# A change to a kernel

A Trainium2 kernel in raw Bass for eight cores. Each change is traced through the code before it is run; then its result is given, and at the end why.

## The inputs

From the reference program:

~~~python
D_MODEL = 1024
BATCH = 8
SEQ = 2048
DEPTH = 2
N_META = 16
BLOCK = 128
META_PAD = BLOCK - N_META
HEAD_DIM = 64
ROPE_THETA = 10000.0
NORM_EPS = 1e-6
NEG_INF = -1e30
SWA_HEADS = D_MODEL // (2 * HEAD_DIM)
SWA_KV_HEADS = SWA_HEADS // 4
SWA_GROUP = SWA_HEADS // SWA_KV_HEADS
SWA_WINDOW = 128
SWA_WIDTH = SWA_HEADS * HEAD_DIM
SWA_KV_WIDTH = SWA_KV_HEADS * HEAD_DIM
CONV_CHANNELS = D_MODEL // 2
CONV_WIDTH = 31
CONV_LN_EPS = 1e-5
SB_HEADS = D_MODEL // HEAD_DIM
SB_WIDTH = SB_HEADS * HEAD_DIM
AB_SPLITS = (SWA_WIDTH, SWA_KV_WIDTH, SWA_KV_WIDTH, SWA_WIDTH, 2 * CONV_CHANNELS, CONV_CHANNELS)
AB_IN = sum(AB_SPLITS)
AB_MIX = SWA_WIDTH + CONV_CHANNELS
SB_SPLITS = (SB_WIDTH, SB_WIDTH, SB_WIDTH, SB_WIDTH)
SB_IN = sum(SB_SPLITS)
N_EVEN = (DEPTH + 1) // 2
N_ODD = DEPTH // 2
def setup_inputs(seed: int = 0) -> dict:
    key = jax.random.key(seed)
    ks = jax.random.split(key, 16)
    f32 = jnp.float32
    nrm = lambda k, s: jax.random.normal(k, s, dtype=f32)
    return {
        "x": nrm(ks[0], (BATCH, SEQ, D_MODEL)),
        "meta_tokens": nrm(ks[1], (N_META, D_MODEL)),
        "ab_pre_norm": 1.0 + 0.05 * nrm(ks[2], (N_EVEN, D_MODEL)),
        "ab_w_in": nrm(ks[3], (N_EVEN, D_MODEL, AB_IN)) * D_MODEL ** -0.5,
        "ab_sinks": nrm(ks[4], (N_EVEN, SWA_HEADS)),
        "ab_conv_w": nrm(ks[5], (N_EVEN, CONV_WIDTH, CONV_CHANNELS)) * CONV_WIDTH ** -0.5,
        "ab_conv_b": 0.02 * nrm(ks[6], (N_EVEN, CONV_CHANNELS)),
        "ab_conv_ln_g": 1.0 + 0.05 * nrm(ks[7], (N_EVEN, CONV_CHANNELS)),
        "ab_conv_ln_b": 0.02 * nrm(ks[8], (N_EVEN, CONV_CHANNELS)),
        "ab_w_pw2": nrm(ks[9], (N_EVEN, CONV_CHANNELS, CONV_CHANNELS)) * CONV_CHANNELS ** -0.5,
        "ab_w_out": nrm(ks[10], (N_EVEN, AB_MIX, D_MODEL)) * AB_MIX ** -0.5,
        "ab_post_norm": 1.0 + 0.05 * nrm(ks[11], (N_EVEN, D_MODEL)),
        "sb_pre_norm": 1.0 + 0.05 * nrm(ks[12], (N_ODD, D_MODEL)),
        "sb_w_in": nrm(ks[13], (N_ODD, D_MODEL, SB_IN)) * D_MODEL ** -0.5,
        "sb_w_out": nrm(ks[14], (N_ODD, SB_WIDTH, D_MODEL)) * SB_WIDTH ** -0.5,
        "sb_post_norm": 1.0 + 0.05 * nrm(ks[15], (N_ODD, D_MODEL)),
    }
~~~

## The kernel

This version passes the check below. Parts that the changes do not touch are left out, as marked.

~~~python
import numpy as np
from contextlib import ExitStack
import concourse.bass as bass
import concourse.mybir as mybir
from concourse.bass_utils import run_bass_kernel_spmd
F32 = mybir.dt.float32
BF16 = mybir.dt.bfloat16
AF = mybir.ActivationFunctionType
ALU = mybir.AluOpType
D = 1024
T = 2176
NB = 17
PAD = 112
SEQ = 2048
NEG = -240000.0
NEG_SB = -30000.0
NOC = 22
W0C = NOC * 128
EPS = 1e-6
C_K, C_V, C_Q, C_GLU, C_GA, C_GB = 0, 1, 2, 6, 14, 18
W0_PARTS = [(0, 2), (2, 6), (6, 10), (10, 14), (14, 18), (18, 22)]
K_ID, K_TRI, K_COMP, K_ONES, K_ONE, K_ID32 = 0, 128, 256, 384, 512, 576
K_SBM = 608
NCB = K_SBM + 512
D_L0M = NCB
NCD = NCB + 256
V_GPRE0, V_GPRE1, V_CW, V_CB, V_LNG, V_LNB = 0, 8, 16, 16 + 128, 16 + 132, 16 + 136
V_META1, V_META0, V_SINK = 156, 157, 158
NVEC = 162
R_GPOST0, R_GPOST1 = 0, 1024
NROW = 2048
class Engine:
    def __init__(self, e):
        self.e = e
        self.seen = {}
    def wait_ge(self, sem, value):
        if value > self.seen.get(sem.name, 0):
            self.seen[sem.name] = value
            self.e.wait_ge(sem, value)
class Arena:
    def __init__(self, ap, nwords):
        self.ap = ap
        self.n = nwords
        self.off = 0
    def f32(self, n):
        assert self.off + n <= self.n, ('SBUF arena overflow', self.off, n, self.n)
        a = self.ap[:, self.off:self.off + n]
        self.off += n
        return a
    def bf16(self, n):
        w = (n + 1) // 2
        return self.f32(w).bitcast(BF16)
    def mark(self):
        return self.off
    def reset(self, m):
        self.off = m
CH = [(0, 4), (4, 4), (8, 4), (12, 3), (15, 2)]
NCH = len(CH)
NT = [1, 2] + [3] * 15
SC = [sum(NT[:n]) for n in range(NB + 1)]
CHUNK_OF = [c for c, (_, nb) in enumerate(CH) for _ in range(nb)]
LAST_MAIN = NCH - 2
def lo_of(c):
    return PAD if c == 0 else 0
def slot_conv(c):
    return 3 * CH[c][1]
def slot_ln(c):
    return 3 * CH[c][1] + 4
def slot_pw(c):
    return 3 * CH[c][1] + 8
def slot_out(c):
    return 3 * CH[c][1] + 12
STEPS = [(j, m) for j in range(8) for m in range(j + 1, -1, -1)]
NS = len(STEPS)
CARRY = [sum(1 for _, m in STEPS[:i] if m > 0) for i in range(NS + 1)]
GROUPS = ([('g', n) for n in range(3)] + [('q', n) for n in range(3)] + [('k', n) for n in range(3)] + [('v', m) for m in range(7)]
          + [('v', 7), ('g', 3), ('q', 3), ('k', 3), ('k', 4), ('v', 8)])
NG = len(GROUPS)
NEARLY = 16
UNITS = [(k, hf) for k, (kind, n) in enumerate(GROUPS) for hf in ((0, 1) if kind in 'gq' or (kind == 'k' and n < 4) else (2,))]
UNIT0 = 2
GATES_EV = 18
def col0(i):
    j, m = STEPS[i]
    return 128 if m == j + 1 else 0
def carried(g):
    return CARRY[NS] * (g // NS) + CARRY[g % NS]
def blocks_of(k):
    kind, n = GROUPS[k]
    return {'g': 4 * n + 5, 'q': 4 * n + 5, 'k': min(4 * n + 4, NB), 'v': min(2 * n + 2, NB)}[kind]
def nslots(it):
    if it < 0:
        return 30
    return slot_out(it) + 2 * CH[it][1] if it < NCH else 11
# ... lines 95 to 122 left out
MAIN = {it: main_items(it) for it in range(-1, NCH + 1)}
def ahead(it, s, d):
    return [i for kind, i in (MAIN[it][s + d] if s + d < len(MAIN[it]) else []) if kind == 'T']
def in_slot(it, s, kind, i):
    return 0 <= s < len(MAIN[it]) and (kind, i) in MAIN[it][s]
def out_blocks(it, s):
    found = []
    for c, t in ((it - 1, s + nslots(it - 1)), (it, s)):
        if 0 <= c < NCH:
            for k in range(CH[c][1]):
                off = t - slot_out(c) - 2 * k
                if 0 <= off <= 9:
                    found.append((c, k, off))
    return found
OUT_BANKS = [(6, 7), (2, 3), (4, 5), (6, 7)]
ITS = [(it, s) for it in range(-1, NCH + 1) for s in range(nslots(it))]
MAIN_BANK = {}
for _it, _s in ITS:
    for _k, _off in [(k, off) for c, k, off in out_blocks(_it, _s) if off == 6]:
        MAIN_BANK[_it, _s, 'T1', _k] = len(MAIN_BANK) % 2
    for _kind, _i in MAIN[_it][_s]:
        MAIN_BANK[_it, _s, _kind, _i] = len(MAIN_BANK) % 2
def build():
    nc = bass.Bass('TRN2', target_bir_lowering=False, dynamic_dma_scratch_size=4096)
    dt = lambda name, shape, kind='ExternalInput': nc.dram_tensor(name, shape, F32, kind=kind).ap()
# ... lines 148 to 160 left out
    x1d = nc.dram_tensor('x1d', [3, 128, 8, 512], BF16, kind='Internal').ap()
    w0_r = w0_d.rearrange('(k p) n -> p k n', p=128)
    rope3 = rope_d.rearrange('p (k n) -> p k n', k=2)
    with ExitStack() as st:
        NW = 56220
        arena_t = st.enter_context(nc.sbuf_tensor('arena', [128, NW], F32))
        ps = st.enter_context(nc.psum_tensor('ps', [128, 4096], F32))
        A = Arena(arena_t, NW)
        def sem(name):
            return st.enter_context(nc.semaphore(name))
        def bank(i):
            return ps[:, i * 512:(i + 1) * 512]
        def bankbf(i):
            return ps[:, i * 512:(i + 1) * 512].bitcast(BF16)
        cst = A.bf16(NCB)
        vecs = A.f32(NVEC)
        rows = A.f32(D)
# ... lines 178 to 180 left out
        ors = A.f32(33)
# ... lines 182 to 234 left out
        mixT1 = A.bf16(8 * SEQ).rearrange('p (k n) -> p k n', k=8)
        qT1s.append(A.bf16(SEQ))
        kT1s.append(A.bf16(9 * 256).rearrange('p (m r k) -> p m r k', m=9, r=2))
        v1s.append(A.bf16(9 * 256).rearrange('p (m r d) -> p m r d', m=9, r=2))
        gT1 = A.bf16(SEQ)
        e_sb = [A.f32(1024).rearrange('p (s r q) -> p s r q', s=2, r=2) for _ in range(4)]
        sx = [A.f32(512).rearrange('p (s q) -> p s q', s=2) for _ in range(2)]
        sp = [A.bf16(512).rearrange('p (s q) -> p s q', s=2) for _ in range(2)]
        a_sb = [A.bf16(1024).rearrange('p (s r q) -> p s r q', s=2, r=2) for _ in range(3)]
        wout1 = A.bf16(8 * D).rearrange('p (k n) -> p k n', k=8)
        hr1 = [A.f32(D) for _ in range(4)]
        ptmp1 = [A.f32(512) for _ in range(2)]
        junk1 = A.bf16(D)
        d_cst, d_mask, d_vecs, d_rows, d_cs = sem('d_cst'), sem('d_mask'), sem('d_vecs'), sem('d_rows'), sem('d_cs')
        d_w0 = [sem('d_w0_%d' % i) for i in range(len(W0_PARTS))]
        d_wpw2, d_wout0, d_wout1, d_out = sem('d_wpw2'), sem('d_wout0'), sem('d_wout1'), sem('d_out')
        d_w1 = [sem('d_w1_%d' % i) for i in range(2)]
        d_xin = [sem('d_xin%d' % i) for i in range(2)]
        d_hl = [sem('d_hl%d' % i) for i in range(3)]
        d_hs = [sem('d_hs%d' % i) for i in range(3)]
        d_us = sem('d_us')
        d_x1s = [sem('d_x1s%d' % i) for i in range(2)]
        d_x1l = [sem('d_x1l%d' % i) for i in range(3)]
        d_hr = [sem('d_hr%d' % i) for i in range(4)]
# ... lines 259 to 266 left out
                                                           sem('s_ln'), sem('s_r'), sem('s_mixa'))
        s_cv, s_y, s_st, s_mean, s_msq, s_var, s_lnv, s_rstd, s_zc, s_z = (
            sem('s_cv'), sem('s_y'), sem('s_st'), sem('s_mean'), sem('s_msq'), sem('s_var'), sem('s_lnv'), sem('s_rstd'),
            sem('s_zc'), sem('s_z'))
        s_cact, s_pw, s_mixc = sem('s_cact'), sem('s_pw'), sem('s_mixc')
        s_op, s_osq, s_oss, s_ome, s_ors, s_oe, s_hadd = (sem('s_op'), sem('s_osq'), sem('s_oss'), sem('s_ome'), sem('s_ors'),
                                                          sem('s_oe'), sem('s_hadd'))
        s_sq1, s_me1, s_rs1, s_xs1, s_xT1, s_xn1 = (sem('s_sq1'), sem('s_me1'), sem('s_rs1'), sem('s_xs1'), sem('s_xT1'),
                                                    sem('s_xn1'))
        s_pj, s_ev, s_gate = sem('s_pj'), sem('s_ev'), sem('s_gate')
        s_pad = sem('s_pad')
        s_z1, s_e, s_t, s_s, s_sp, s_P, s_cy, s_X, s_a, s_o, s_mix = (
            sem('s_z1'), sem('s_e'), sem('s_t'), sem('s_s'), sem('s_sp'), sem('s_P'), sem('s_cy'), sem('s_X'), sem('s_a'),
            sem('s_o'), sem('s_mix'))
        def dims(c):
            b0, nb = CH[c]
            return b0, nb, lo_of(c), nb * 128
        def sync_program(e):
            sp_ = Engine(e)
            def load_x(b):
                if b == 0:
                    sp_.wait_ge(s_zx, 1)
                    e.dma_start(out=xin[0][PAD:128, :], in_=meta_d).then_inc(d_xin[0], 16)
                elif b < NB:
                    sp_.wait_ge(s_xs, b - 1)
                    e.dma_start(out=xin[b % 2], in_=x_d[(b - 1) * 128:b * 128, :]).then_inc(d_xin[b % 2], 16)
            def load_residual(b):
                if b == 0:
                    sp_.wait_ge(s_zh, 1)
                    e.dma_start(out=hres[0][PAD:128, :], in_=meta_d).then_inc(d_hl[0], 16)
                else:
                    sp_.wait_ge(s_xs1, b - 2)
                    sp_.wait_ge(d_hs[b % 3], 16 * (b // 3))
                    e.dma_start(out=hres[b % 3], in_=x_d[(b - 1) * 128:b * 128, :]).then_inc(d_hl[b % 3], 16)
            def load_tables(c):
                b0, nb, lo, nt = dims(c)
                sp_.wait_ge(s_rope, 5 * c)
                e.dma_start(out=cs[:, :, 0:nt], in_=rope3[:, :, b0 * 128:b0 * 128 + nt]).then_inc(d_cs, 16)
            def shift_copies(c):
                b0, nb, lo, nt = dims(c)
                sp_.wait_ge(s_u, 4 * c + 4)
                sp_.wait_ge(s_halo, c + 1)
                sp_.wait_ge(s_cv, 4 * c)
                for s in range(4):
                    for q in range(4):
                        e.dma_start(out=ustack[32 * s:32 * s + 32, q:16:4, 0:nt - lo + 28],
                                    in_=ubuf[32 * q:32 * q + 32, :, s:s + nt - lo + 28]).then_inc(d_us, 16)
# ... lines 314 to 316 left out
            load_tables(0)
            e.dma_start(out=rows, in_=rows_d[:, R_GPOST0:R_GPOST0 + D]).then_inc(d_rows, 16)
            for it, s in ITS:
                for b in ahead(it, s, 0):
# ... lines 321 to 325 left out
                for c, k, off in out_blocks(it, s):
# ... lines 327 to 329 left out
                    if off == 3:
                        sp_.wait_ge(s_hadd, 2 * b + 2)
                        e.dma_start(out=hd[b * 128:(b + 1) * 128, :], in_=hres[b % 3]).then_inc(d_hs[b % 3], 16)
                    if off == 7 and b < 12:
                        sp_.wait_ge(s_xn1, b + 1)
                        e.dma_start(out=x1d[b // 4][:, :, b % 4 * 128:b % 4 * 128 + 128],
                                    in_=x1s[b % 2].rearrange('p (k n) -> p k n', k=8)).then_inc(d_x1s[b % 2], 16)
                if (it, s) == (NCH - 1, 0):
                    sp_.wait_ge(s_pgb, 4 * NCH)
                    sp_.wait_ge(d_x1s[0], 16 * 6)
                    sp_.wait_ge(d_x1s[1], 16 * 6)
                    for t in range(3):
                        e.dma_start(out=xnT1[:, :, 512 * t:512 * t + 512], in_=x1d[t]).then_inc(d_x1l[t], 16)
            sp_.wait_ge(s_oe, 2 * NB)
            e.dma_start(out=rows, in_=rows_d[:, R_GPOST1:R_GPOST1 + D]).then_inc(d_rows, 16)
            sp_.wait_ge(s_xn1, NB)
            for i in range(3):
                sp_.wait_ge(d_hs[i], 16 * len(range(i, NB, 3)))
            for b in range(1, NB + 4):
                if b >= 5:
                    sp_.wait_ge(s_hadd, 2 * NB + 2 * (b - 4))
                    e.dma_start(out=out_d[(b - 5) * 128:(b - 4) * 128, :], in_=hr1[b % 4]).then_inc(d_out, 16)
                if b < NB:
                    if b >= 5:
                        sp_.wait_ge(d_out, 16 * (b - 4))
                    e.dma_start(out=hr1[b % 4], in_=hd[b * 128:(b + 1) * 128, :]).then_inc(d_hr[b % 4], 16)
            sp_.wait_ge(d_out, 16 * (NB - 1))
        def pool_program(e):
            po = Engine(e)
            e.dma_start(out=cst, in_=cst_d[:, 0:NCB]).then_inc(d_cst, 16)
# ... lines 360 to 367 left out
            e.dma_start(out=wout0, in_=wout0_d.rearrange('(k p) n -> p k n', p=128)).then_inc(d_wout0, 16)
            po.wait_ge(s_mh, 1)
            def inverse_rms(b):
                po.wait_ge(s_sq, b + 1)
                e.tensor_scalar(out=rs0[:, b:b + 1], in0=ss0[:, b:b + 1], scalar1=EPS, scalar2=None, op0=ALU.add).then_inc(s_me, 1)
                po.wait_ge(s_me, b + 1)
                e.tensor_tensor(out=rs0[:, b:b + 1], in0=rs0[:, b:b + 1], in1=mhalf, op=ALU.pow).then_inc(s_rs, 1)
            def inverse_rms_out(n):
                po.wait_ge(s_osq, 2 * n + 2)
                e.tensor_tensor(out=osum[:, n:n + 1], in0=ostat[:, 2 * n:2 * n + 1], in1=ostat[:, 2 * n + 1:2 * n + 2],
                                op=ALU.add).then_inc(s_oss, 1)
                po.wait_ge(s_oss, n + 1)
                e.tensor_scalar(out=osum[:, n:n + 1], in0=osum[:, n:n + 1], scalar1=EPS, scalar2=None, op0=ALU.add).then_inc(s_ome, 1)
                po.wait_ge(s_ome, n + 1)
                e.tensor_tensor(out=ors[:, n:n + 1], in0=osum[:, n:n + 1], in1=mhalf, op=ALU.pow).then_inc(s_ors, 1)
            def mix_attention(n):
                c = CHUNK_OF[n]
                b0, nb, lo, nt = dims(c)
                q0 = lo if n == 0 else 0
                w = 128 - q0
                bi = n - b0
                po.wait_ge(s_og, n + 1)
                po.wait_ge(s_r, n + 1)
                po.wait_ge(s_op, 2 * b0)
                e.tensor_tensor(out=mixT[:, 0:4, bi * 128 + q0:bi * 128 + 128],
                                in0=og[:, 0:4 * w].rearrange('p (i q) -> p i q', i=4),
                                in1=den[:, 0:4 * w].rearrange('p (i q) -> p i q', i=4), op=ALU.mult).then_inc(s_mixa, 1)
            inverse_rms(0)
            inverse_rms(1)
            for it, s in ITS:
# ... lines 398 to 407 left out
                for c, k, off in out_blocks(it, s):
# ... lines 409 to 411 left out
                    if off == 2:
                        for half in range(2):
                            po.wait_ge(d_hl[b % 3], 16 * (b // 3 + 1))
                            po.wait_ge(s_oe, 2 * b + half + 1)
                            hs = hres[b % 3][:, half * 512:half * 512 + 512]
                            e.tensor_tensor(out=hs, in0=hs, in1=ptmp[half], op=ALU.add).then_inc(s_hadd, 1)
                    if off == 4:
                        po.wait_ge(s_sq1, b + 1)
                        e.tensor_scalar(out=rs1[:, b:b + 1], in0=ss1[:, b:b + 1], scalar1=EPS, scalar2=None,
                                        op0=ALU.add).then_inc(s_me1, 1)
                        po.wait_ge(s_me1, b + 1)
                        e.tensor_tensor(out=rs1[:, b:b + 1], in0=rs1[:, b:b + 1], in1=mhalf, op=ALU.pow).then_inc(s_rs1, 1)
                for kind, i in MAIN[it][s]:
                    c = it + 1
                    if kind in 'kq':
                        b0, nb, lo, nt = dims(c)
                        r = 5 * c + (0 if kind == 'k' else i + 1)
                        po.wait_ge(s_rope, r + 1)
                        if kind == 'k':
                            dst = kT[:, b0 * 128 + lo:b0 * 128 + nt]
                        else:
                            po.wait_ge(s_sc, SC[CH[c - 2][0] + CH[c - 2][1]] if c >= 2 else 0)
                            dst = qTs[c % 2][:, i, lo:nt]
                        e.tensor_tensor(out=dst, in0=ropeA[:, 0:nt - lo], in1=ropeB[:, 0:nt - lo], op=ALU.add).then_inc(s_radd, 1)
                for b in ahead(it, s, 2):
                    inverse_rms(b)
                if (it, s) == (NCH - 1, 0):
                    po.wait_ge(s_pgb, 4 * NCH)
                    po.wait_ge(s_xs, NB)
                    for c in range(2):
                        e.dma_start(out=w1b[c], in_=w1_d[c].rearrange('(k p) n -> p k n', p=128)).then_inc(d_w1[c % 2], 16)
                    e.memset(kT1s[0][:, 8, :, 64:128], 0.0).then_inc(s_pad, 1)
                    e.memset(v1s[0][:, 8, :, :], 0.0).then_inc(s_pad, 1)
            po.wait_ge(s_xn1, NB)
            po.wait_ge(s_hadd, 2 * NB)
            e.memset(kT1s[1][:, 8, :, 64:128], 0.0).then_inc(s_pad, 1)
            e.memset(v1s[1][:, 8, :, :], 0.0).then_inc(s_pad, 1)
            for i in range(3):
                po.wait_ge(d_hs[i], 16 * len(range(i, NB, 3)))
            e.dma_start(out=wout1, in_=wout1_d.rearrange('(k p) n -> p k n', p=128)).then_inc(d_wout1, 16)
            def pair_sum(g):
                c0 = col0(g % NS)
                po.wait_ge(s_t, g + 1)
                po.wait_ge(s_sp, g - 1)
                e.tensor_tensor(out=sx[g % 2][:, :, c0:256], in0=e_sb[g % 4][:, :, 0, c0:256], in1=e_sb[g % 4][:, :, 1, c0:256],
                                op=ALU.add).then_inc(s_s, 1)
            for g in range(8 * NS):
                pair_sum(g)
                if g % NS == UNIT0 + len(UNITS) and g // NS < 6:
                    c = g // NS + 2
                    po.wait_ge(s_pj, NG * c)
                    e.dma_start(out=w1b[c % 2], in_=w1_d[c].rearrange('(k p) n -> p k n', p=128)).then_inc(d_w1[c % 2], 16)
            for b in range(1, NB):
                inverse_rms_out(NB + b - 1)
                for half in range(2):
                    po.wait_ge(d_hr[b % 4], 16 * ((b - 1) // 4 + 1))
                    po.wait_ge(s_oe, 2 * (NB + b - 1) + half + 1)
                    hs = hr1[b % 4][:, half * 512:(half + 1) * 512]
                    e.tensor_tensor(out=hs, in0=hs, in1=ptmp1[half], op=ALU.add).then_inc(s_hadd, 1)
        def pe_program(e):
            pe = Engine(e)
            freed = []
            def rotate():
                if len(freed) >= 2:
                    s, v = freed[-2]
                    pe.wait_ge(s, v)
                return len(freed) % 2
            def transposes(src, bk):
                for kc in range(8):
                    m_ = e.transpose(out=bankbf(bk)[:, kc * 128:(kc + 1) * 128], in_=src[:, kc * 128:(kc + 1) * 128], identity=ident)
                return m_
            def proj(c, bk, oc):
                b0, nb, lo, nt = dims(c)
                pe.wait_ge(s_xn, b0 + nb)
                for i, (a, z) in enumerate(W0_PARTS):
                    if a <= oc < z:
                        pe.wait_ge(d_w0[i], 16)
                for kc in range(8):
                    m_ = e.matmul(out=bank(bk)[:, 0:nt - lo], lhsT=w0[:, kc, oc * 128:(oc + 1) * 128],
                                  rhs=xnTs[c % 2][:, kc, lo:nt], start=kc == 0, stop=kc == 7)
                return m_
# ... lines 493 to 583 left out
            def statistics(c, i):
                lo, nt = dims(c)[2:]
                pe.wait_ge(s_y, 8 * c + 2 * i + 2)
                if i == 0:
                    n = CH[c][0] + CH[c][1]
                    pe.wait_ge(s_den, n)
                    pe.wait_ge(s_og, n)
                e.matmul(out=bank(6)[:, 0:nt - lo], lhsT=ones512, rhs=ybf[i % 2][:, 0:nt - lo], start=i == 0, stop=i == 3)
                e.matmul(out=bank(7)[:, 0:nt - lo], lhsT=ones512, rhs=ysq[i % 2][:, 0:nt - lo], start=i == 0,
                         stop=i == 3).then_inc(s_st, 1)
            def convolution(c, i):
                b0, nb, lo, nt = dims(c)
                pe.wait_ge(d_us, 256 * (c + 1))
                pe.wait_ge(s_cw, 16)
                pe.wait_ge(s_p, SC[b0 + nb])
                for t in range(8):
                    for q in range(4):
                        m_ = e.matmul(out=bank(2 + i)[32 * q:32 * q + 32, 0:nt - lo], lhsT=cw[:, 4 * i + q, t, :],
                                      rhs=ustack[:, 4 * i + q, 4 * t:4 * t + nt - lo], start=t == 0, stop=t == 7,
                                      skip_group_check=True)
                m_.then_inc(s_cv, 1)
            def second_pointwise(c, oc):
                lo, nt = dims(c)[2:]
                pe.wait_ge(d_wpw2, 16)
                pe.wait_ge(s_zc, 4 * c + 4)
                for kc in range(4):
                    pe.wait_ge(s_cact, 4 * c + kc + 1)
                    m_ = e.matmul(out=bank(2 + oc)[:, 0:nt - lo], lhsT=wpw2[:, kc, oc * 128:(oc + 1) * 128], rhs=cact[:, kc, 0:nt - lo],
                                  start=kc == 0, stop=kc == 3)
                m_.then_inc(s_pw, 1)
# ... lines 614 to 628 left out
            def project(c, k, hf, bk):
                kind, n = GROUPS[k]
                pe.wait_ge(d_w1[c % 2], 16 * (c // 2 + 1))
                if c == 0:
                    for t in range(3):
                        pe.wait_ge(d_x1l[t], 16 if blocks_of(k) > 4 * t else 0)
                    pe.wait_ge(s_xn1, blocks_of(k) if blocks_of(k) > 12 else 0)
                if kind == 'v':
                    nk = 128 if n < 8 else 64
                    for r in range(2):
                        for kc in range(8):
                            m_ = e.matmul(out=bank(bk)[0:nk, r * 128:(r + 1) * 128],
                                          lhsT=xnT1[:, kc, 256 * n + r:256 * n + 2 * nk:2], rhs=w1b[c % 2][:, kc, 256:384],
                                          start=kc == 0, stop=kc == 7)
                    m_.then_inc(s_pj, 1)
                    return
                col, b0, nb = {'q': (0, 1 + 4 * n, 4), 'k': (128, 4 * n, 4 if n < 4 else 1), 'g': (384, 1 + 4 * n, 4)}[kind]
                for kc in [range(0, 4), range(4, 8), range(8)][hf]:
                    m_ = e.matmul(out=bank(bk)[:, 0:128 * nb], lhsT=w1b[c % 2][:, kc, col:col + 128], rhs=xnT1[:, kc, b0 * 128:(b0 + nb) * 128],
                                  start=kc == 0, stop=kc == 7)
                if hf != 0:
                    m_.then_inc(s_pj, 1)
# ... lines 651 to 693 left out
            def sums(g):
                i = g % NS
                j, m = STEPS[i]
                c0 = col0(i)
                pe.wait_ge(s_sp, g + 1)
                if m == j + 1:
                    pe.wait_ge(s_X, g)
                e.matmul(out=Pb[:, :, c0:256], lhsT=tri, rhs=sp[g % 2][:, :, c0:256], start=m == j + 1, stop=m == 0,
                         skip_group_check=True).then_inc(s_P, 1)
            def carry(g):
                i = g % NS
                c0 = col0(i)
                if STEPS[i][1] > 0:
                    pe.wait_ge(s_X, g + 1)
                    e.matmul(out=Pb[:, :, c0:256], lhsT=comp, rhs=sp[g % 2][:, :, c0:256], start=False, stop=False,
                             skip_group_check=True).then_inc(s_cy, 1)
            def weighted(g):
                c, i = g // NS, g % NS
                j, m = STEPS[i]
                c0 = col0(i)
                pe.wait_ge(s_a, g + 1)
                if m == j + 1:
                    pe.wait_ge(s_mix, 8 * c + j)
                for r in range(2):
                    for s in range(2):
                        m_ = e.matmul(out=bank(6)[s * 64:(s + 1) * 64, c0:256], lhsT=v1s[c % 2][:, m, r, s * 64:(s + 1) * 64],
                                      rhs=a_sb[g % 3][:, s, r, c0:256], start=m == j + 1 and r == 0, stop=m == 0 and r == 1,
                                      skip_group_check=True)
                m_.then_inc(s_o, 1)
            pe.wait_ge(s_pad, 4)
            pe.wait_ge(s_oe, 2 * NB)
            for g in range(3):
                scores(g)
            for g in range(8 * NS):
                c, i = g // NS, g % NS
                sums(g)
                if g + 3 < 8 * NS:
                    scores(g + 3)
                if c < 7 and 0 <= i - UNIT0 < len(UNITS):
                    k, hf = UNITS[i - UNIT0]
                    if hf != 1:
                        pe.wait_ge(s_ev, NG * (c + 1) + k)
                    project(c + 1, k, hf, 7)
                if g >= 1:
                    weighted(g - 1)
                carry(g)
            weighted(8 * NS - 1)
            pe.wait_ge(d_wout1, 16)
            for b in range(1, NB):
                for half in range(2):
                    u = 2 * (b - 1) + half
                    pe.wait_ge(s_mix, 64)
                    if u >= 4:
                        pe.wait_ge(s_oe, 2 * NB + u - 3)
                    for c in range(8):
                        m = e.matmul(out=bank(u % 4), lhsT=mixT1[:, c, (b - 1) * 128:b * 128],
                                     rhs=wout1[:, c, half * 512:(half + 1) * 512], start=c == 0, stop=c == 7)
                    m.then_inc(s_op, 1)
        def act_program(e):
            ac = Engine(e)
            squared = [(s_sq, 0)]
            def square(b):
                ac.wait_ge(*squared[-1])
                squared.append((s_sq, b + 1))
                ac.wait_ge(d_xin[b % 2], 16 * (b // 2 + 1))
                e.activation(out=junk, in_=xin[b % 2], func=AF.Square, scale=1.0 / 32.0, accum_out=ss0[:, b:b + 1]).then_inc(s_sq, 1)
            def out_square(n, half, bk, junk_):
                ac.wait_ge(s_op, 2 * n + half + 1)
                ac.wait_ge(*squared[-1])
                squared.append((s_osq, 2 * n + half + 1))
                e.activation(out=junk_[:, half * 512:(half + 1) * 512], in_=bank(bk), func=AF.Square, scale=1.0 / 32.0,
                             accum_out=ostat[:, 2 * n + half:2 * n + half + 1]).then_inc(s_osq, 1)
            def probabilities(n, ti):
                w = 16 if n == 0 else 128
                b0_bank = 4 if n >= 2 and ti == 1 else 2
                bias = vecs[:, V_META0:V_META0 + 1] if ti == NT[n] - 1 else 0.0
                ac.wait_ge(s_sc, SC[n] + ti + 1)
                ac.wait_ge(s_av, n)
                e.activation(out=pT[ti][:, :, 0:4 * w],
                             in_=ps[:, 512 * b0_bank:512 * b0_bank + 1024].rearrange('p (g q) -> p g q', g=2)[:, :, 0:4 * w],
                             func=AF.Exp, scale=0.125, bias=bias).then_inc(s_p, 1)
            def reciprocal(n):
                w = 16 if n == 0 else 128
                ac.wait_ge(s_den, n + 1)
                e.activation(out=den[:, 0:4 * w], in_=den[:, 0:4 * w], func=AF.Ln).then_inc(s_ln, 1)
                ac.wait_ge(s_ln, n + 1)
                e.activation(out=den[:, 0:4 * w], in_=den[:, 0:4 * w], func=AF.Exp, scale=-1.0).then_inc(s_r, 1)
            def conv_out(c, i):
                lo, nt = dims(c)[2:]
                ac.wait_ge(s_cv, 4 * c + i + 1)
                ac.wait_ge(s_st, 4 * c + i - 1)
                bias = vecs[:, V_CB + i:V_CB + i + 1]
                e.activation(out=ybf[i % 2][:, 0:nt - lo], in_=bank(2 + i)[:, 0:nt - lo], func=AF.Identity, bias=bias).then_inc(s_y, 1)
                e.activation(out=ysq[i % 2][:, 0:nt - lo], in_=bank(2 + i)[:, 0:nt - lo], func=AF.Square, bias=bias).then_inc(s_y, 1)
            def norm_of_conv(c):
                n = dims(c)[3] - dims(c)[2]
                ac.wait_ge(s_st, 4 * c + 4)
                ac.wait_ge(s_z, 4 * c)
                e.activation(out=var_sb[:, 0:n], in_=bank(6)[:, 0:n], func=AF.Square).then_inc(s_msq, 1)
                e.activation(out=mean_sb[:, 0:n], in_=bank(6)[:, 0:n], func=AF.Copy).then_inc(s_mean, 1)
                ac.wait_ge(s_var, c + 1)
                e.activation(out=var_sb[:, 0:n], in_=var_sb[:, 0:n], func=AF.Ln, bias=1e-5).then_inc(s_lnv, 1)
                ac.wait_ge(s_lnv, c + 1)
                e.activation(out=var_sb[:, 0:n], in_=var_sb[:, 0:n], func=AF.Exp, scale=-0.5).then_inc(s_rstd, 1)
            def conv_act(c, i):
                n = dims(c)[3] - dims(c)[2]
                ac.wait_ge(s_z, 4 * c + i + 1)
                ac.wait_ge(s_pw, 4 * c)
                e.activation(out=cact[:, i, 0:n], in_=zn[i % 2][:, 0:n], func=AF.Silu, scale=vecs[:, V_LNG + i:V_LNG + i + 1],
                             bias=vecs[:, V_LNB + i:V_LNB + i + 1]).then_inc(s_cact, 1)
# ... lines 804 to 830 left out
            for it, s in ITS:
# ... lines 832 to 855 left out
                for c, k, off in out_blocks(it, s):
# ... lines 857 to 859 left out
                    if off == 4:
                        ac.wait_ge(s_hadd, 2 * b + 2)
                        ac.wait_ge(*squared[-1])
                        squared.append((s_sq1, b + 1))
# ... lines 864 to 869 left out
            def gates(c):
                ac.wait_ge(s_ev, NG * c + GATES_EV)
                ac.wait_ge(s_mix, 8 * c)
                e.activation(out=gT1, in_=graw, func=AF.Silu).then_inc(s_gate, 1)
            def expo(g):
                i = g % NS
                c0 = col0(i)
                ac.wait_ge(s_z1, g + 1)
                ac.wait_ge(s_a, g - 3)
                zs = ps[:, 1024 * (g % 2):1024 * (g % 2) + 1024].rearrange('p (s r q) -> p s r q', s=2, r=2)
                bias = vecs[:, V_META1:V_META1 + 1] if STEPS[i][1] == 0 else 0.0
                e.activation(out=e_sb[g % 4][:, :, :, c0:256], in_=zs[:, :, :, c0:256], func=AF.Exp, bias=bias).then_inc(s_e, 1)
            def logs(g):
                c0 = col0(g % NS)
                ac.wait_ge(s_s, g + 1)
                ac.wait_ge(s_P, g - 1)
                ac.wait_ge(s_cy, carried(g - 1) if g >= 1 else 0)
                e.activation(out=sp[g % 2][:, :, c0:256], in_=sx[g % 2][:, :, c0:256], func=AF.Ln, bias=1.0).then_inc(s_sp, 1)
            def expo_sums(g):
                c0 = col0(g % NS)
                ac.wait_ge(s_P, g + 1)
                ac.wait_ge(s_a, g)
                e.activation(out=bank(5).rearrange('p (s q) -> p s q', s=2)[:, :, c0:256],
                             in_=bank(4).rearrange('p (s q) -> p s q', s=2)[:, :, c0:256], func=AF.Exp, scale=-1.0).then_inc(s_X, 1)
            gates(0)
            expo(0)
            expo(1)
            for g in range(8 * NS):
                logs(g)
                if g + 2 < 8 * NS:
                    expo(g + 2)
                expo_sums(g)
                if g % NS == 0 and g > 0:
                    gates(g // NS)
            for b in range(1, NB):
                for half in range(2):
                    out_square(NB + b - 1, half, (2 * (b - 1) + half) % 4, junk1)
        def dve_program(e):
            dv = Engine(e)
            def scale_block(b):
                dv.wait_ge(s_rs, b + 1)
                dv.wait_ge(s_xT, b - 1)
                e.tensor_scalar(out=xs[b % 2], in0=xin[b % 2], scalar1=rs0[:, b:b + 1], scalar2=None, op0=ALU.mult).then_inc(s_xs, 1)
            def scale_out(n, banks, ptmp_):
                dv.wait_ge(s_ors, n + 1)
                dv.wait_ge(d_rows, 16 if n < NB else 32)
                for half in range(2):
                    dv.wait_ge(s_hadd, 2 * n - 1 + half)
                    e.scalar_tensor_tensor(out=ptmp_[half], in0=bank(banks[half]), scalar=ors[:, n:n + 1],
                                           in1=rows[:, half * 512:(half + 1) * 512], op0=ALU.mult, op1=ALU.mult).then_inc(s_oe, 1)
            def attended(n):
                c = CHUNK_OF[n]
                q0 = PAD if n == 0 else 0
                w = 128 - q0
                bi = n - CH[c][0]
# ... lines 925 to 929 left out
                e.tensor_tensor(out=den[:, 0:4 * w].rearrange('p (i q) -> p i q', i=4),
                                in0=bank(7)[:, 0:4 * w].rearrange('p (i q) -> p i q', i=4),
                                in1=esink.unsqueeze(2).to_broadcast([128, 4, w]), op=ALU.add).then_inc(s_den, 1)
                e.tensor_tensor(out=og[:, 0:4 * w].rearrange('p (i q) -> p i q', i=4),
                                in0=bank(6)[:, 0:4 * w].rearrange('p (i q) -> p i q', i=4),
                                in1=gaT[:, :, bi * 128 + q0:bi * 128 + 128], op=ALU.mult).then_inc(s_og, 1)
            def centre(c, i):
                n = dims(c)[3] - dims(c)[2]
                dv.wait_ge(s_mean, c + 1)
                dv.wait_ge(s_cact, 4 * c + i - 1)
                dv.wait_ge(s_radd, 5 * min(c + 2, NCH))
                e.scalar_tensor_tensor(out=zn[i % 2][:, 0:n], in0=bank(2 + i)[:, 0:n], scalar=vecs[:, V_CB + i:V_CB + i + 1],
                                       in1=mean_sb[:, 0:n], op0=ALU.add, op1=ALU.subtract).then_inc(s_zc, 1)
            def scale_conv(c, i):
                n = dims(c)[3] - dims(c)[2]
                dv.wait_ge(s_rstd, c + 1)
                dv.wait_ge(s_zc, 4 * c + i + 1)
                e.tensor_tensor(out=zn[i % 2][:, 0:n], in0=zn[i % 2][:, 0:n], in1=var_sb[:, 0:n], op=ALU.mult).then_inc(s_z, 1)
            def rotary(c, r, bk):
                n = dims(c)[3] - dims(c)[2]
                lo = lo_of(c)
                dv.wait_ge(d_cs, 16 * (c + 1))
                dv.wait_ge(s_radd, 5 * c + r)
                dv.wait_ge(s_cact, 4 * (c - 1) if c >= 2 else 0)
                e.tensor_tensor(out=ropeA[:, 0:n], in0=bank(bk)[:, 0:n], in1=cs[:, 0, lo:lo + n], op=ALU.mult)
                for q in range(4):
                    src = 32 * (q ^ 1)
                    m_ = e.tensor_tensor(out=ropeB[32 * q:32 * q + 32, 0:n], in0=bank(bk)[src:src + 32, 0:n],
                                         in1=cs[src:src + 32, 1, lo:lo + n], op=ALU.mult)
                m_.then_inc(s_rope, 1)
            def gained(dst, bk, gcol):
                return e.tensor_tensor(out=dst, in0=bankbf(bk).rearrange('p (k n) -> p k n', k=8),
                                       in1=vecs[:, gcol:gcol + 8].unsqueeze(2).to_broadcast([128, 8, 128]), op=ALU.mult)
            def evict(c, k, bk):
                kind, n = GROUPS[k]
                st_ = c % 2
                dv.wait_ge(s_pj, NG * c + k + 1)
                dv.wait_ge(s_o, NS * (c - 1))
                if kind == 'g':
                    dv.wait_ge(s_gate, c)
                    m_ = e.tensor_copy(out=graw[:, 512 * n:512 * n + 512], in_=bank(bk))
                elif kind == 'q':
                    m_ = e.tensor_scalar(out=qT1s[st_][:, 512 * n:512 * n + 512], in0=bank(bk), scalar1=0.125, scalar2=None, op0=ALU.mult)
                elif kind == 'k' and n < 4:
                    m_ = e.tensor_copy(out=kT1s[st_][:, 2 * n:2 * n + 2, :, :], in_=bank(bk).rearrange('p (m k r) -> p m r k', m=2, r=2))
                elif kind == 'k':
                    m_ = e.tensor_copy(out=kT1s[st_][:, 8, :, 0:64], in_=bank(bk)[:, 0:128].rearrange('p (k r) -> p r k', r=2))
                else:
                    nk = 128 if n < 8 else 64
                    dv.wait_ge(s_pad, 2 + 2 * st_ if n == 8 else 0)
                    m_ = e.tensor_copy(out=v1s[st_][0:nk, n, :, :], in_=bank(bk)[0:nk, 0:256].rearrange('p (r d) -> p r d', r=2))
                m_.then_inc(s_ev, 1)
# ... lines 982 to 1014 left out
            for it, s in ITS:
# ... lines 1016 to 1041 left out
                for c, k, off in reversed(out_blocks(it, s)):
# ... lines 1043 to 1045 left out
                    if off == 5:
                        dv.wait_ge(s_rs1, b + 1)
                        dv.wait_ge(s_xT1, b - 1)
                        e.tensor_scalar(out=xs1[b % 2], in0=hres[b % 3], scalar1=rs1[:, b:b + 1], scalar2=None,
                                        op0=ALU.mult).then_inc(s_xs1, 1)
                    if off == 6:
                        dv.wait_ge(s_xT1, b + 1)
# ... lines 1053 to 1063 left out
            dv.wait_ge(s_xn1, NB)
            dv.wait_ge(s_hadd, 2 * NB)
            def product(g):
                c0 = col0(g % NS)
                dv.wait_ge(s_e, g + 1)
                eb = e_sb[g % 4]
                e.scalar_tensor_tensor(out=eb[:, :, 1, c0:256], in0=eb[:, :, 0, c0:256], scalar=1.0, in1=eb[:, :, 1, c0:256],
                                       op0=ALU.add, op1=ALU.mult).then_inc(s_t, 1)
            def weights(g):
                c0 = col0(g % NS)
                dv.wait_ge(s_t, g + 1)
                dv.wait_ge(s_X, g + 1)
                dv.wait_ge(s_o, g - 2)
                X = bank(5).rearrange('p (s q) -> p s q', s=2)[:, :, c0:256]
                e.tensor_tensor(out=a_sb[g % 3][:, :, :, c0:256], in0=e_sb[g % 4][:, :, :, c0:256],
                                in1=X.unsqueeze(2).to_broadcast([128, 2, 2, 256 - c0]), op=ALU.mult).then_inc(s_a, 1)
            def gated(c, j):
                dv.wait_ge(s_o, NS * c + STEPS.index((j, 0)) + 1)
                dv.wait_ge(s_gate, c + 1)
                e.tensor_tensor(out=mixT1[:, c, 256 * j:256 * j + 256], in0=bank(6)[:, 0:256], in1=gT1[:, 256 * j:256 * j + 256],
                                op=ALU.mult).then_inc(s_mix, 1)
            product(0)
            product(1)
            for g in range(8 * NS):
                c, i = g // NS, g % NS
                if g + 2 < 8 * NS:
                    product(g + 2)
                if g >= 1 and STEPS[(g - 1) % NS][1] == 0:
                    gated((g - 1) // NS, STEPS[(g - 1) % NS][0])
                weights(g)
                if c < 7 and 0 <= i - UNIT0 < len(UNITS) and UNITS[i - UNIT0][1] != 0:
                    evict(c + 1, UNITS[i - UNIT0][0], 7)
            gated(7, 7)
            for b in range(1, NB):
                u = 2 * (b - 1)
                scale_out(NB + b - 1, (u % 4, u % 4 + 1), ptmp1)
        with nc.Block() as block:
            block.tensor(pe_program)
            block.scalar(act_program)
            block.vector(dve_program)
            block.gpsimd(pool_program)
            block.sync(sync_program)
    return nc
def _consts():
    c = np.zeros((128, NCD), np.float32)
# ... lines 1109 to 1122 left out
def _rope_tables():
    p = np.arange(128)
    d = p % 64
    i = d % 32
    inv = (10000.0 ** (-(i.astype(np.float32)) / np.float32(32.0))).astype(np.float32)
    pos = np.maximum(np.arange(T) - PAD, 0).astype(np.float32)
    ang = (pos[None, :] * inv[:, None]).astype(np.float32)
    cos = np.cos(ang).astype(np.float32)
    sin = np.sin(ang).astype(np.float32)
    sgn = np.where(d < 32, 1.0, -1.0).astype(np.float32)[:, None]
    return np.ascontiguousarray(np.concatenate([cos, sin * sgn], axis=1).astype(np.float32))
def _pair_heads(w):
    wh = w.reshape(w.shape[0], 8, 64)
    return np.concatenate([wh[:, [i, 4 + i], :].reshape(w.shape[0], 128) for i in range(4)], axis=1)
def _layout_w0(w_in):
    q, k, v, ga, glu, gb = np.split(w_in, [512, 640, 768, 1280, 2304], axis=1)
    a, b = glu[:, :512], glu[:, 512:]
    turn = np.concatenate([x[:, i * 128:(i + 1) * 128] for i in range(4) for x in (b, a)], axis=1)
    return np.ascontiguousarray(np.concatenate([k, v, _pair_heads(q), turn, _pair_heads(ga), gb], axis=1).astype(np.float32))
def _layout_wout0(w):
    return np.ascontiguousarray(np.concatenate([_pair_heads(w[:512].T).T, w[512:]], axis=0).astype(np.float32))
def _layout_w1(w_in):
    q, k, v, g = np.split(w_in, 4, axis=1)
    out = np.empty((8, D, 512), np.float32)
    for c in range(8):
        sl = slice(c * 128, (c + 1) * 128)
        out[c] = np.concatenate([q[:, sl], k[:, sl], v[:, sl], g[:, sl]], axis=1)
    return out
def _fm(vec, nchunk):
    return np.ascontiguousarray(np.asarray(vec, np.float32).reshape(nchunk, 128).T)
def _conv_taps(w):
    w32 = np.zeros((32, 512), np.float32)
    w32[:31] = w
    return w32.reshape(8, 4, 16, 32).transpose(1, 3, 2, 0).reshape(128, 128)
_NC_CACHE = {}
# ... lines 1158 to 1172 left out
    rows = np.zeros((128, NROW), np.float32)
# ... lines 1174 to 1187 left out
~~~

## The check

Each version is built for the chip and then run in the instruction-level simulator with its race detector on. The run must end, and the outputs must be finite and agree with the reference within bounds. A version can fail by a data race, a semaphore race, a deadlock, NaN or inf, wrong values, a read of memory that it has not written, or a refusal by the build. The simulator fills memory that was never written with NaN and refuses most reads of bytes that still belong to an earlier tile.

## Change 1, to the kernel above

~~~diff
--- before.py
+++ after.py
@@ -134,6 +134,11 @@
                 if 0 <= off <= 9:
                     found.append((c, k, off))
     return found
+OUT_STEP = []
+for _u in range(32):
+    OUT_STEP.append(max(STEPS.index((_u // 4, 0)) + 2, OUT_STEP[-1] + 1 if OUT_STEP else 0))
+def out_bank(u):
+    return 7 if OUT_STEP[u] < NS else u % 4
 OUT_BANKS = [(6, 7), (2, 3), (4, 5), (6, 7)]
 ITS = [(it, s) for it in range(-1, NCH + 1) for s in range(nslots(it))]
 MAIN_BANK = {}
@@ -243,7 +248,7 @@
         a_sb = [A.bf16(1024).rearrange('p (s r q) -> p s r q', s=2, r=2) for _ in range(3)]
         wout1 = A.bf16(8 * D).rearrange('p (k n) -> p k n', k=8)
         hr1 = [A.f32(D) for _ in range(4)]
-        ptmp1 = [A.f32(512) for _ in range(2)]
+        yg = [A.f32(512) for _ in range(4)]
         junk1 = A.bf16(D)
         d_cst, d_mask, d_vecs, d_rows, d_cs = sem('d_cst'), sem('d_mask'), sem('d_vecs'), sem('d_rows'), sem('d_cs')
         d_w0 = [sem('d_w0_%d' % i) for i in range(len(W0_PARTS))]
@@ -273,6 +278,7 @@
                                                           sem('s_oe'), sem('s_hadd'))
         s_sq1, s_me1, s_rs1, s_xs1, s_xT1, s_xn1 = (sem('s_sq1'), sem('s_me1'), sem('s_rs1'), sem('s_xs1'), sem('s_xT1'),
                                                     sem('s_xn1'))
+        s_yg, s_yr = sem('s_yg'), sem('s_yr')
         s_pj, s_ev, s_gate = sem('s_pj'), sem('s_ev'), sem('s_gate')
         s_pad = sem('s_pad')
         s_z1, s_e, s_t, s_s, s_sp, s_P, s_cy, s_X, s_a, s_o, s_mix = (
@@ -347,7 +353,7 @@
                 sp_.wait_ge(d_hs[i], 16 * len(range(i, NB, 3)))
             for b in range(1, NB + 4):
                 if b >= 5:
-                    sp_.wait_ge(s_hadd, 2 * NB + 2 * (b - 4))
+                    sp_.wait_ge(s_yr, 2 * (b - 4))
                     e.dma_start(out=out_d[(b - 5) * 128:(b - 4) * 128, :], in_=hr1[b % 4]).then_inc(d_out, 16)
                 if b < NB:
                     if b >= 5:
@@ -455,19 +461,27 @@
                 po.wait_ge(s_sp, g - 1)
                 e.tensor_tensor(out=sx[g % 2][:, :, c0:256], in0=e_sb[g % 4][:, :, 0, c0:256], in1=e_sb[g % 4][:, :, 1, c0:256],
                                 op=ALU.add).then_inc(s_s, 1)
+            def finish_block(b):
+                inverse_rms_out(NB + b - 1)
+                po.wait_ge(s_ors, NB + b)
+                for half in range(2):
+                    u = 2 * (b - 1) + half
+                    po.wait_ge(d_hr[b % 4], 16 * ((b - 1) // 4 + 1))
+                    po.wait_ge(s_yg, u + 1)
+                    hs = hr1[b % 4][:, half * 512:(half + 1) * 512]
+                    e.scalar_tensor_tensor(out=hs, in0=yg[u % 4], scalar=ors[:, NB + b - 1:NB + b], in1=hs, op0=ALU.mult,
+                                           op1=ALU.add).then_inc(s_yr, 1)
             for g in range(8 * NS):
                 pair_sum(g)
                 if g % NS == UNIT0 + len(UNITS) and g // NS < 6:
                     c = g // NS + 2
                     po.wait_ge(s_pj, NG * c)
                     e.dma_start(out=w1b[c % 2], in_=w1_d[c].rearrange('(k p) n -> p k n', p=128)).then_inc(d_w1[c % 2], 16)
+                if g // NS == 7 and g % NS - 1 in OUT_STEP and OUT_STEP.index(g % NS - 1) % 2 == 1:
+                    finish_block(OUT_STEP.index(g % NS - 1) // 2 + 1)
             for b in range(1, NB):
-                inverse_rms_out(NB + b - 1)
-                for half in range(2):
-                    po.wait_ge(d_hr[b % 4], 16 * ((b - 1) // 4 + 1))
-                    po.wait_ge(s_oe, 2 * (NB + b - 1) + half + 1)
-                    hs = hr1[b % 4][:, half * 512:(half + 1) * 512]
-                    e.tensor_tensor(out=hs, in0=hs, in1=ptmp1[half], op=ALU.add).then_inc(s_hadd, 1)
+                if OUT_STEP[2 * b - 1] >= NS - 1:
+                    finish_block(b)
         def pe_program(e):
             pe = Engine(e)
             freed = []
@@ -720,6 +734,20 @@
                                       rhs=a_sb[g % 3][:, s, r, c0:256], start=m == j + 1 and r == 0, stop=m == 0 and r == 1,
                                       skip_group_check=True)
                 m_.then_inc(s_o, 1)
+            def output1(u):
+                b, half = u // 2 + 1, u % 2
+                pe.wait_ge(d_wout1, 16)
+                pe.wait_ge(s_mix, 56 + u // 4 + 1)
+                if out_bank(u) == 7:
+                    pe.wait_ge(s_ev, NG * 8)
+                    pe.wait_ge(s_yg, u)
+                    pe.wait_ge(s_osq, 2 * NB + u)
+                else:
+                    pe.wait_ge(s_e, 8 * NS)
+                for c in range(8):
+                    m_ = e.matmul(out=bank(out_bank(u)), lhsT=mixT1[:, c, (b - 1) * 128:b * 128],
+                                  rhs=wout1[:, c, half * 512:(half + 1) * 512], start=c == 0, stop=c == 7)
+                m_.then_inc(s_op, 1)
             pe.wait_ge(s_pad, 4)
             pe.wait_ge(s_oe, 2 * NB)
             for g in range(3):
@@ -734,21 +762,15 @@
                     if hf != 1:
                         pe.wait_ge(s_ev, NG * (c + 1) + k)
                     project(c + 1, k, hf, 7)
+                if c == 7 and i in OUT_STEP:
+                    output1(OUT_STEP.index(i))
                 if g >= 1:
                     weighted(g - 1)
                 carry(g)
             weighted(8 * NS - 1)
-            pe.wait_ge(d_wout1, 16)
-            for b in range(1, NB):
-                for half in range(2):
-                    u = 2 * (b - 1) + half
-                    pe.wait_ge(s_mix, 64)
-                    if u >= 4:
-                        pe.wait_ge(s_oe, 2 * NB + u - 3)
-                    for c in range(8):
-                        m = e.matmul(out=bank(u % 4), lhsT=mixT1[:, c, (b - 1) * 128:b * 128],
-                                     rhs=wout1[:, c, half * 512:(half + 1) * 512], start=c == 0, stop=c == 7)
-                    m.then_inc(s_op, 1)
+            for u in range(32):
+                if OUT_STEP[u] >= NS:
+                    output1(u)
         def act_program(e):
             ac = Engine(e)
             squared = [(s_sq, 0)]
@@ -901,9 +923,12 @@
                 expo_sums(g)
                 if g % NS == 0 and g > 0:
                     gates(g // NS)
-            for b in range(1, NB):
-                for half in range(2):
-                    out_square(NB + b - 1, half, (2 * (b - 1) + half) % 4, junk1)
+                if g // NS == 7 and g % NS in OUT_STEP:
+                    u = OUT_STEP.index(g % NS)
+                    out_square(NB + u // 2, u % 2, 7, junk1)
+            for u in range(32):
+                if OUT_STEP[u] >= NS:
+                    out_square(NB + u // 2, u % 2, out_bank(u), junk1)
         def dve_program(e):
             dv = Engine(e)
             def scale_block(b):
@@ -912,7 +937,7 @@
                 e.tensor_scalar(out=xs[b % 2], in0=xin[b % 2], scalar1=rs0[:, b:b + 1], scalar2=None, op0=ALU.mult).then_inc(s_xs, 1)
             def scale_out(n, banks, ptmp_):
                 dv.wait_ge(s_ors, n + 1)
-                dv.wait_ge(d_rows, 16 if n < NB else 32)
+                dv.wait_ge(d_rows, 16)
                 for half in range(2):
                     dv.wait_ge(s_hadd, 2 * n - 1 + half)
                     e.scalar_tensor_tensor(out=ptmp_[half], in0=bank(banks[half]), scalar=ors[:, n:n + 1],
@@ -1082,6 +1107,13 @@
                 dv.wait_ge(s_gate, c + 1)
                 e.tensor_tensor(out=mixT1[:, c, 256 * j:256 * j + 256], in0=bank(6)[:, 0:256], in1=gT1[:, 256 * j:256 * j + 256],
                                 op=ALU.mult).then_inc(s_mix, 1)
+            def gained_output(u):
+                half = u % 2
+                dv.wait_ge(d_rows, 32)
+                dv.wait_ge(s_op, 2 * NB + u + 1)
+                dv.wait_ge(s_yr, u - 3)
+                e.tensor_tensor(out=yg[u % 4], in0=bank(out_bank(u)), in1=rows[:, half * 512:(half + 1) * 512],
+                                op=ALU.mult).then_inc(s_yg, 1)
             product(0)
             product(1)
             for g in range(8 * NS):
@@ -1093,10 +1125,12 @@
                 weights(g)
                 if c < 7 and 0 <= i - UNIT0 < len(UNITS) and UNITS[i - UNIT0][1] != 0:
                     evict(c + 1, UNITS[i - UNIT0][0], 7)
+                if c == 7 and i in OUT_STEP:
+                    gained_output(OUT_STEP.index(i))
             gated(7, 7)
-            for b in range(1, NB):
-                u = 2 * (b - 1)
-                scale_out(NB + b - 1, (u % 4, u % 4 + 1), ptmp1)
+            for u in range(32):
+                if OUT_STEP[u] >= NS:
+                    gained_output(u)
         with nc.Block() as block:
             block.tensor(pe_program)
             block.scalar(act_program)
~~~

### Trace

1. The hunks in order.
 - `OUT_STEP`, `out_bank`: schedule of 32 half-block outputs; bank 7 inside layer-1 chunk 7, else `u % 4`.
 - `ptmp1` (2×512 words) becomes `yg` (4×512 words), 4 KiB more per partition.
 - New semaphores `s_yg`, `s_yr`.
 - sync: the store of `hr1` waits on `s_yr` instead of `s_hadd`.
 - Pool: `finish_block(b)` replaces the tail; it is also called inside the `pair_sum` loop.
 - PE: `output1(u)` in the loop and the tail.
 - ACT: `out_square` in the loop and the tail.
 - DVE: `scale_out` loses its 32 branch; `gained_output(u)` in the loop and the tail.

2. `OUT_STEP` by hand. STEPS for j has j+2 entries, so NS = 2+3+...+9 = 44. The index of (j,0) is 1, 4, 8, 13, 19, 26, 34, 43. Adding 2 gives 3, 6, 10, 15, 21, 28, 36, 45. u=0..3: 3,4,5,6. u=4: max(6,7)=7, then 8,9,10. u=8: max(10,11)=11..14. u=12: 15..18. u=16: 21..24. u=20: 28..31. u=24: 36..39. u=28: 45..48. So u 0–27 run in the loop on bank 7, and u 28–31 run in the tail on banks 0–3. No step equals 44, and no in-loop step equals 43.

3. Space. `NW = 56220` words is 224,880 bytes. Growth is 1024 words, or 4,096 bytes. Is there room? Several allocations, lines 178–180 and 182–234, are left out, including the resets, so the total cannot be formed. The assert in `f32` would stop the build if it failed. The printed lines show no overflow.

4. Does `output1(u)` wait for its `mixT1` columns? For u=0, b=1, columns 0–127 come from j=0; u//4=0 gives `s_mix >= 57`. Chunk c contributes 8 increments, so 56 is all of chunks 0–6 and 57 is `gated(7, 0)`. For u=4, b=3, columns 256–383 need j=1, value 58. For u=27, u//4=6, value 63. For u=28, value 64. These match.

5. Can PE reach that wait without a cycle? At u=0, i=3, PE needs `gated(7,0)`. DVE issues it at loop i=2 (g-1 has i=1), and it needs `s_o` for step 1. PE issues `weighted(step 1)` at i=2, before `output1` at i=3. DVE at i=2 first issues `product(g+2)` for step 4, needing `expo` of step 4, whose scores PE issues at i=1. At u=4, i=7: `gated` for index 4 is issued by DVE at i=5. Fine. At u=24, i=36: index 34 is gated at i=35, and PE issued `weighted(34)` at i=35. In each case PE's earlier work suffices.

6. Bank 7 reuse on PE. `s_ev >= NG*8`: NG is counted as 3+3+3+7+6 = 22. Evictions for chunks 0–7 give 176 increments; chunk 7's are made during c=6, one per group. UNITS: k groups with n<4 are split, k n=4 is not, v is not: g 4, q 4, k n<4 4 are split (24 units) and 10 single, so 34 units at i=2..35. All done before c=7. For successive u: `s_yg >= u` means DVE read u-1; `s_osq >= 2*NB+u` means ACT has squared u-1. `s_osq` counts layer 0 as 34, as `out_square` uses `2*n+half+1`. So write against both readers is ordered.

7. Two readers of bank 7: ACT `out_square` and DVE `gained_output`. Both wait on `s_op >= 34+u+1` alone: ACT `s_op, 2*(NB+u//2)+u%2+1 = 34+u+1`, DVE `2*NB+u+1`. Does anything order them against each other? `gained_output` waits on `d_rows`, `s_op`, `s_yr` u-3. `out_square` waits on `s_op` and its previous square. Neither names `s_osq` for u or `s_yg` for u. In the Trainium skill's PSUM page, two different engines on one bank and quadrant collide, and ScalarE-read with VectorE-read is listed explicitly as raising it. Bank 7, all 128 partitions, both reading 512 columns.

8. How did the former code order them? `scale_out` waited on `s_ors >= n+1`, made by Pool's `inverse_rms_out`, which waited on `s_osq >= 2n+2`; so DVE read after ACT's squares of both halves. The removed wait carried this order. In the new code scale by `ors` moved to Pool, and DVE no longer waits for it.

9. Is there an indirect order at u=0, c=7, i=3? ACT issues `out_square(u=0)` after `expo_sums(g)` at i=3; DVE issues `gained_output(0)` after `weights(g)`, which waits `s_X >= g+1`, the increment by `expo_sums(g)`. So DVE follows `expo_sums(g)` but not the square that ACT issues after it. ACT's square itself waits on PE only. DVE's own `s_t` and `s_o` waits concern earlier steps. For DVE the nearest later ACT evidence would be the `s_e` or `s_X` waited for in loop step g+1, which come after `gained_output` in its program. In the other direction, ACT's next wait that reflects DVE, `s_a >= g+1` in `expo_sums(g+1)`, comes after the square. Nothing orders the two reads. Both become ready on the same `s_op` increment, so overlap is likely rather than remote.

10. Same in the tail: u=28 on bank 0; both engines wait on `s_op >= 63` and read bank 0. Again unordered, though distinct u use distinct banks.

11. Is a read against a read in the check's sense? The list of races names a PSUM bank conflict among them, and both reads cover the same bank and quadrants. Do passing lines elsewhere have ACT and DVE both reading a bank concurrently? `conv_out` and `centre` on bank 2+i: `centre` waits `s_mean`, which follows `s_st >= 4c+4`, which follows `s_y`. `norm_of_conv` reads bank 6 twice on ACT only; the DVE side on the left-out lines is not visible. `expo_sums` writes bank 5 and reads 4; `weights` reads 5 after `s_X`. The printed passing pairs are ordered.

12. Remaining places. `yg[u%4]` reuse: `s_yr >= u-3` means Pool has read u-4. `hr1` is read and written in place by Pool after `d_hr`; `d_hr` value for b=1 is 16, b=16 is 64; sync loads b after `d_out` of 16*(b-4). `s_yr` is 2*(b-4) at store. Good. `rows` is reloaded after `s_oe >= 2*NB`, and `d_rows >= 32` guards it.

13. Pool's `scalar_tensor_tensor` has SBUF operands only, and `ors` is guarded by `s_ors >= NB+b`. `s_oss`, `s_ome` and `s_ors` continue in order with n = NB+b-1. In-loop `finish_block` follows steps 4, 6, ... one step later, at i=5 for b=1. It waits on `s_osq` 36 and `s_yg` 2, made at step 4 by ACT and DVE. `finish_block(14)`: OUT_STEP[27]=39, at i=40. Tail: OUT_STEP[2b-1] >= 43 selects b=15 (46) and 16 (48). No block is missed.

14. Does the in-loop Pool stall close a cycle? ACT `logs(g+1)` needs `s_s`, made before `finish_block` at the same Pool step. DVE `gained_output(u)` at u=4 needs `s_yr >= 1`, Pool's b=1 at i=5, before step 7. u=7 at i=10 needs `s_yr` 4, b=2 at i=7. Pool at i=5 needs `d_hr[1]`, loaded by sync early. No cycle appears. In the tail `s_e >= 8*NS` frees banks 0–3 from the scores' reader.

15. Weighing: waits, counts and bank reuse by PE hold. The certain structural gap is the ACT and DVE reading of bank 7 for the same u with only PE's common increment before them, present from u=0. It is met before the tail and does not depend on left-out lines. No wrong value or hang is visible beside it. The forecast is a bank conflict reported as a data race; the doubt is whether the detector counts two reads.

Verdict before the run: it fails with a data race (chance of passing: 22 in 100).

### Result

The version was refused by the build.

~~~text
ValueError: I-18979: Engine Pool is invalid for TensorScalarPtr instruction. Must be DVE. A scalar_tensor_tensor runs only on the Vector engine (DVE), and the compiler refuses the program. Use nc.vector.scalar_tensor_tensor
  line 1216, in kernel: _NC_CACHE['nc'] = build()
  line 1138, in build: block.gpsimd(pool_program)
  line 481, in pool_program: finish_block(OUT_STEP.index(g % NS - 1) // 2 + 1)
  line 472, in finish_block: e.scalar_tensor_tensor(out=hs, in0=yg[u % 4], scalar=ors[:, NB + b - 1:NB + b], in1=hs, op0=ALU.mult,
~~~

## Trying a fix

Message I-18979 refuses a TensorScalarPtr instruction on engine Pool: a `scalar_tensor_tensor` runs only on the Vector engine. It comes from `finish_block`, which change 1 added to `pool_program` to form `yg[u % 4] * ors + hs` in one instruction. Step 13 checked its memories and counts, not its engine. No other printed Pool line uses the form. Pool needs a multiply and an add, both `tensor_tensor`, which it already runs, with `ors` broadcast and a wait between them. `s_hadd` stands at 2 * NB = 34 and is otherwise unused from then on, so it can count the 32 products. Keeping the work on Pool spares DVE the wait for `s_ors`. That removed wait had also put DVE's read of the bank after ACT's; `gained_output` gets an `s_osq` wait in its place.

~~~diff
--- before.py
+++ after.py
@@ -470,6 +470,8 @@
                     po.wait_ge(s_yg, u + 1)
                     hs = hr1[b % 4][:, half * 512:(half + 1) * 512]
-                    e.scalar_tensor_tensor(out=hs, in0=yg[u % 4], scalar=ors[:, NB + b - 1:NB + b], in1=hs, op0=ALU.mult,
-                                           op1=ALU.add).then_inc(s_yr, 1)
+                    e.tensor_tensor(out=yg[u % 4], in0=yg[u % 4], in1=ors[:, NB + b - 1:NB + b].to_broadcast([128, 512]),
+                                    op=ALU.mult).then_inc(s_hadd, 1)
+                    po.wait_ge(s_hadd, 2 * NB + u + 1)
+                    e.tensor_tensor(out=hs, in0=hs, in1=yg[u % 4], op=ALU.add).then_inc(s_yr, 1)
             for g in range(8 * NS):
                 pair_sum(g)
@@ -1113,4 +1115,5 @@
                 dv.wait_ge(s_op, 2 * NB + u + 1)
                 dv.wait_ge(s_yr, u - 3)
+                dv.wait_ge(s_osq, 2 * NB + u + 1)
                 e.tensor_tensor(out=yg[u % 4], in0=bank(out_bank(u)), in1=rows[:, half * 512:(half + 1) * 512],
                                 op=ALU.mult).then_inc(s_yg, 1)
~~~

Pool keeps only `tensor_tensor` here, and `s_yr` still follows the last read of `yg`. The product for u brings `s_hadd` to 34 + u + 1. The new `s_osq` wait closes no cycle: ACT's square for u needs PE's output u, which needs DVE only up to u - 1. The remaining doubts are the one-column broadcast on Pool, the refusal having hidden every run-time fault, and the left-out lines. Chance of passing: 77 in 100.

The patched version passed the check.

The run confirms the edits together in the simulator; nothing ran on a chip. The patch cures the refusal, giving up the fused instruction; the DVE engine could have run it. The `s_osq` wait, which ends the overlap of two reads of one bank, was not tested alone. "needs DVE only up to u - 1" is false: PE's output u also needs `s_mix`, whose `gated` DVE issues earlier. That `s_hadd` is "otherwise unused" is likely, given left-out lines.

## Why change 1 failed

The rule comes from the message: this fused form exists on the Vector engine alone, and operands, shapes and waits play no part. The refusal comes while `build()` constructs the program, before any instruction is simulated. Before the change `scale_out` on DVE did the scaling by `ors`, and of the scaling and the residual add Pool's tail did only the add, as a `tensor_tensor`.

On a chip. The build refuses this version, so no program exists and nothing reaches a chip.

The trace in hindsight. Step 13 went wrong: "Pool's `scalar_tensor_tensor` has SBUF operands only, and `ors` is guarded". It assumed that the engine has the instruction. In the kernel before the change every printed `scalar_tensor_tensor` (`scale_out`, `centre`, `product`) stands in `dve_program`, while printed Pool compute uses only `tensor_tensor`, `tensor_scalar` with the immediate `EPS`, and `memset`. That made this the first such call printed on Pool. Step 15 therefore ranked a run-time conflict first, though a refusal by the build precedes every run. Step 11 is also false where it says that the list of races names a PSUM bank conflict: the check lists data races and semaphore races and does not mention bank conflicts.

Steps 7 to 10 named a second hazard: ACT and DVE both read the same bank after one `s_op` increment. The reasoning follows the printed waits and the PSUM collision rule of the Trainium skill, but no run shows whether the check would report it. The patched version does not have it: `gained_output` waits on `s_osq, 2 * NB + u + 1`, so DVE reads after ACT's square.

To carry over. When a change moves arithmetic to another engine or fuses two operations there, check first that this engine has the instruction itself, not only that its operands lie in a legal memory: `scalar_tensor_tensor` builds only on the Vector engine.
